# A change to a kernel

A Trainium2 kernel in raw Bass. Each change is traced through the code before it is run; then its result is given, and at the end why.

## The inputs

From the reference program:

~~~python
D_MODEL = 1024
BATCH = 1
SEQ = 512
DEPTH = 1
POOL_WINDOWS = (2, 4, 8, 16)
POOL_WIDTH = D_MODEL // 2
POOL_GROUP = POOL_WIDTH // len(POOL_WINDOWS)
HEAD_DIM = 64
N_HEADS = (D_MODEL // 2) // HEAD_DIM
N_KV_HEADS = 2
ATTN_WIDTH = N_HEADS * HEAD_DIM
KV_WIDTH = N_KV_HEADS * HEAD_DIM
WINDOW = 128
BLOCK = 128
ROPE_THETA = 500000.0
ROT_DIM = HEAD_DIM // 4
MIX_WIDTH = POOL_WIDTH + ATTN_WIDTH
IN_WIDTH = POOL_WIDTH + ATTN_WIDTH + 2 * KV_WIDTH
D_FF = 2816
EPS = 1e-6
NEG_INF = -1e30
NSA_HEADS = 8
NSA_KV_GROUPS = 2
NSA_GROUP = NSA_HEADS // NSA_KV_GROUPS
NSA_WIDTH = NSA_HEADS * HEAD_DIM
NSA_KV_WIDTH = NSA_KV_GROUPS * HEAD_DIM
CMP_BLOCK = 32
CMP_STRIDE = 16
CMP_SPAN = CMP_BLOCK // CMP_STRIDE
CMP_HIDDEN = 256
SLC_BLOCK = 64
SLC_RATIO = SLC_BLOCK // CMP_STRIDE
SLC_TOPK = 16
OVERLAP_W = (1, 2, 2, 2, 1)
WINDOW_2 = 512
WIN_QBLOCK = 128
REL_BUCKETS = 32
REL_MAX_DIST = 128
RWKV_HEADS = 8
RWKV_WIDTH = RWKV_HEADS * HEAD_DIM
LORA_W = 64
LORA_A = 64
def setup_inputs(seed=0):
    out = dict(first_inputs(seed))
    for name, value in second_inputs(seed + 1).items():
        if name != "x":
            out[name + "_2"] = value
    return out
def setup_inputs(seed=0):
    import zlib
    import numpy as np
    out = dict(_drawn_inputs(seed))
    spreads = {}
    factors = {'sinks': 6.346,
     'ffn2_post': 3.291,
     'q_norm_g_2': 8.0,
     'k_norm_g_2': 8.0,
     'cmp_pe_k_2': 8.0,
     'cmp_pe_v_2': 5.617,
     'rwkv_w2_2': 7.624,
     'rwkv_a0_2': 7.147,
     'rwkv_k_k_2': 24.587,
     'rwkv_k_a_2': 4.198,
     'rwkv_ln_g_2': 3.003,
     'rwkv_ln_b_2': 52.203,
     'conv_b_2': 8.0,
     'rel_bias_2': 7.447}
    for name, (base, spread) in spreads.items():
        noise = np.random.default_rng([zlib.crc32(name.encode()), seed]).standard_normal(out[name].shape)
        drawn = base * np.exp(spread * noise) if base else spread * noise
        out[name] = jnp.asarray(drawn.astype(out[name].dtype))
    for name, factor in factors.items():
        out[name] = (out[name] * factor).astype(out[name].dtype)
    return out
~~~

## The kernel

This version passes the check below. Parts that the changes do not touch are left out, as marked.

~~~python
import math
from contextlib import ExitStack
import concourse.bass as bass
from concourse import mybir
F32 = mybir.dt.float32
F32R = mybir.dt.float32r
I32 = mybir.dt.int32
ACT = mybir.ActivationFunctionType
ALU = mybir.AluOpType
AX_X = mybir.AxisListType.X
P = 128
S = 512
D = 1024
KD = D // P
NT = S // P
# ... lines 16 to 18 left out
NH = 8
HD = 64
C = 64
NCH = S // C
KAPPA = math.exp(-0.5)
CMP_H = 256
NCMP = S // 16 - 1
ROUND = 12582912.0
PI_BELOW = 3.1415925
RING = 4
# ... lines 29 to 33 left out
FIRST = {}
_n = 0
for _stage, _count in STREAM:
    FIRST[_stage] = _n
# ... lines 38 to 44 left out
COL = {}
_n = 0
for _name, _count in PARAMS:
    COL[_name] = _n
    _n += _count
# ... lines 50 to 57 stand in the diff
          ("ffn2_in", 1), ("ffn2_post", 1), ("nsa_in", 1), ("head", 7), ("kk", 4), ("gn", 4), ("conv_in", 1))
UPS = (("ffn1", KF), ("ffn2", KF))
OUTS = (("ffn1", KD), ("wout", KD), ("ffn2", KD))
FAMILIES = {
# ... lines 62 to 66 left out
    "a_ready": UPS + (("conv", KF),), "sq": OUTS, "acc": OUTS, "y_read": OUTS, "scaled": OUTS,
    "acc_zero": tuple((tag, 1) for tag, _ in OUTS),
# ... lines 69 to 75 stand in the diff
for _kind, _stages in FAMILIES.items():
    _n = 0
# ... lines 78 to 80 left out
def build(nc, x, positions, params, const, mix_const, w_pool, w_ffn1_gu, w_ffn1_down, w_in, w_out, w_ffn2_gu,
          w_ffn2_down, w_nsa, nsa_const, rel_bias, distance_code, cmp_pe, cmp_w1, cmp_w2,
          w_rwkv, rwkv_const, rwkv_w2a2, rwkv_g2, w_gates, w_merge, w_out_2, w_conv_up, w_conv_down, out):
    with ExitStack() as ctx:
        def sb(name, shape, dt=F32):
            return ctx.enter_context(nc.sbuf_tensor(name, shape, dt))
        sems = {}
        def sem(name):
            name = SHARED.get(name, (name, 0))[0]
            if name not in sems:
                sems[name] = ctx.enter_context(nc.semaphore(name))
            return sems[name]
        def nth(name, count):
            return sem(name), count + SHARED.get(name, (name, 0))[1]
# ... lines 95 to 102 stand in the diff
        x_place = ctx.enter_context(nc.sbuf_tensor("x_place", [P, KD * S], F32))
        prm = sb("prm", [P, NPARAM])
        cst = sb("cst", [P, 2, P])
        ident, ones = cst[:, 0, :], cst[:, 1, :]
# ... lines 107 to 110 left out
        sq = sb("sq", [P, 2, S])
        acc = sb("acc", [P, S])
        rstd = sb("rstd", [P, S])
        tmp = sb("tmp", [P, 2, S])
# ... lines 115 to 119 left out
        PC = sb("PC", [P, 4, NCH])
        bank = [ctx.enter_context(nc.psum_tensor(f"bank{i}", [P, S], F32)) for i in range(8)]
        with ExitStack() as scope:
            h_hi = scope.enter_context(nc.sbuf_tensor("h_hi", [P, KD, S], F32R))
# ... lines 124 to 129 stand in the diff
        with ExitStack() as scope:
            a_hi = scope.enter_context(nc.sbuf_tensor("a_hi", [P, KF, S], F32R))
            a_lo = scope.enter_context(nc.sbuf_tensor("a_lo", [P, KF, S], F32R))
        with ExitStack() as scope:
            x_tok = scope.enter_context(nc.sbuf_tensor("x_tok", [P, NT, D], F32))
        with ExitStack() as scope:
            def in_a(name, shape, dt=F32):
                return scope.enter_context(nc.sbuf_tensor(name, shape, dt))
# ... lines 138 to 151 left out
            PAD = 16
            win = in_a("win", [P, 2, PAD + S])
# ... lines 154 to 157 left out
        with ExitStack() as scope:
            with ExitStack() as early:
                def in_e(name, shape, dt=F32):
                    return early.enter_context(nc.sbuf_tensor(name, shape, dt))
                zn = in_e("zn", [P, 11, S])
# ... lines 163 to 168 stand in the diff
            toeplitz = in_a("toeplitz", [P, NH, S])
            qn = in_a("qn", [P, 4, S])
# ... lines 171 to 180 left out
            pe_in = in_a("pe_in", [P, 2, 16])
            hid = in_a("hid", [P, 2, 64])
            hid2 = in_a("hid2", [P, 2, 64])
            kcn = in_a("kcn", [P, 2 * NCMP])
            vct = in_a("vct", [NCMP, 2, HD])
# ... lines 186 to 191 stand in the diff
            return by_tile(x)[:, :, ::-1]
        def param(name, k=0):
            return prm[:, COL[name] + k:COL[name] + k + 1]
        with ExitStack() as scope:
# ... lines 196 to 208 stand in the diff
        with ExitStack() as scope:
            with ExitStack() as early:
                oA2 = early.enter_context(nc.sbuf_tensor("oA2", [P, 4, S], F32))
# ... lines 212 to 215 left out
        fill_dram = nc.dram_tensor("rwkv_and_gates", (P, NFILL * S), F32)
# ... lines 217 to 220 left out
        def _(sp):
            sp.dma_start(cst[:, :, :], const.rearrange("p (a b) -> p a b", a=2)).then_inc(sem("const_in"), 16)
# ... lines 223 to 228 left out
            def stream(c0, n, source, first=False):
                if first:
                    for u in range(RING):
                        load(u, u, source(u), first=True)
                with sp.Fori(1 if first else 0, n // RING) as i:
                    for u in range(RING):
                        load(i * RING + (c0 + u), (c0 + u) % RING, source(i * RING + u))
                for u in range(n - n % RING, n):
                    load(c0 + u, (c0 + u) % RING, source(u))
# ... lines 238 to 244 left out
            def whole(w):
                return lambda c: w[bass.ds(c, 1), :, :].rearrange("a p n -> (a p) n")
# ... lines 247 to 258 left out
            sp.dma_start(rel[0:32, :], rel_bias).then_inc(sem("nsa_small_in"), 16)
            sp.dma_start(code[:, :], distance_code).then_inc(sem("nsa_small_in"), 16)
            sp.dma_start(pe_in[:, :, :], cmp_pe.rearrange("v p j -> p v j")).then_inc(sem("nsa_small_in"), 16)
# ... lines 262 to 265 left out
            sp.dma_start(cw1[:, :, :], cmp_w1[0].rearrange("(j p) n -> p j n", p=P)).then_inc(sem("cw1_in"), 16)
            stream(FIRST["nsa"], 11, whole(w_nsa))
            sp.wait_ge(*nth("nsa_h_ready", KD))
            sp.dma_start(x_dram.ap(), xT[:, :, :].rearrange("p a b -> p (a b)")).then_inc(sem("x_out"), 16)
            sp.dma_start(rcs[:, :], rwkv_const[:, 2 * S:]).then_inc(sem("rwkv_small_in"), 16)
            sp.dma_start(mask4[:, :], rwkv_const[:, 0:S]).then_inc(sem("rwkv_small_in"), 16)
            sp.dma_start(reset[:, :], rwkv_const[:, S:2 * S]).then_inc(sem("rwkv_small_in"), 16)
# ... lines 273 to 291 stand in the diff
            sp.wait_ge(*nth("gn_gate", 4))
            sp.dma_start(xT[:, :, :].rearrange("p a b -> p (a b)"), x_dram.ap()).then_inc(sem("x_back"), 16)
            stream(FIRST["merge"] + RING, KD - RING, lambda c: whole(w_merge)(c + RING))
# ... lines 295 to 297 left out
            for n in range(NT):
                sp.wait_ge(*nth("out_copied", 2 * (n + 1)))
                sp.dma_start(out[0, n * P:(n + 1) * P, :],
                             yT[:, 2 * n:2 * n + 2, :].rearrange("p a b -> p (a b)")).then_inc(sem("out_done"), 16)
            sp.wait_ge(*nth("out_done", 16 * NT))
# ... lines 303 to 312 left out
                                        ALU.subtract).then_inc(sem("w_split"), 1)
            def stream(c0, n, first=False):
                if first:
                    for u in range(RING):
                        split(u, 0, u, first=True)
                with pool.Fori(1 if first else 0, n // RING) as i:
                    for u in range(RING):
                        v = c0 + u
                        split(i * RING + v, i + v // RING, v % RING)
                for u in range(n - n % RING, n):
                    v = c0 + u
                    split(v, v // RING, v % RING)
# ... lines 325 to 357 left out
        def _(pe):
# ... lines 359 to 379 left out
                            last.then_inc(sem("w_used"), 1)
# ... lines 381 to 393 left out
                            last.then_inc(sem("w_used"), 1)
# ... lines 395 to 509 left out
            def job_bank():
                if job[0] >= 2:
                    pe.wait_ge(*nth("nsa_read", job[0] - 1))
                job[0] += 1
                return bank[2 + (job[0] - 1) % 2]
# ... lines 515 to 524 stand in the diff
                b = job_bank()
                for n in range(NT):
# ... lines 527 to 549 left out
            for v in range(2):
                pe.wait_ge(*nth("head_rstd_used", v + 1))
                for g in range(2):
                    nc.tensor.matmul(job_bank()[:, :], dup2[g], zn[:, v, :], start=True, stop=True)\
                        .then_inc(sem("nsa_job"), 1)
# ... lines 555 to 571 stand in the diff
                b = job_bank()
# ... lines 573 to 581 left out
                else:
                    for g in range(2):
                        for h in range(2):
                            last = nc.tensor.matmul(b[0:NCMP, g * HD:(g + 1) * HD], hid[:, h, g * NCMP:(g + 1) * NCMP],
                                                    cw2[:, 1, h, 0:HD], start=(h == 0), stop=(h == 1),
                                                    skip_group_check=True)
# ... lines 588 to 650 left out
            for u, (n, g) in enumerate(units):
                if u + 1 < len(units):
# ... lines 653 to 663 stand in the diff
                elif step == 3:
                    pe.wait_ge(*nth("lora_read", m + 1))
                    pe.wait_ge(*nth("rw_square", m + 1))
                    nc.tensor.matmul(bank[3][:, :], head_ones2, sq[:, 0, :], start=True, stop=True)\
                        .then_inc(sem("rw_head_sum"), 1)
                    pe.wait_ge(*nth("rk_product", m + 1))
                    nc.tensor.matmul(bank[7][:, :], head_ones2, sq[:, 1, :], start=True, stop=True)\
# ... lines 671 to 701 stand in the diff
                                                   ident)
                    last.then_inc(sem("level_turned"), 1)
                for k in range(1, 6):
# ... lines 705 to 721 left out
                    for half in range(2):
                        for u in range(4):
                            last = nc.tensor.matmul(bank[2 if half else 6][:, u * P:(u + 1) * P], X[:, half, u, :],
# ... lines 725 to 731 stand in the diff
                                                mats[:, half, u, 2 * P:3 * P], Vt[:, n, 64 * e:64 * e + 64],
                                                start=True, stop=True, skip_group_check=True)
                    last.then_inc(sem("akv"), 1)
                for half in range(2):
                    pe.wait_ge(*nth("akv_read", 2 * m + half + 1))
                    pe.wait_ge(*nth("dt_ready", 12 * m + 10 + half + 1))
                    for u, (n, e) in enumerate(rounds[half]):
                        b = bank[1 if half else 5]
                        nc.tensor.matmul(b[:, u * P:u * P + HD], DT[:, half, u, :], AkV[:, half, u, :],
                                         start=True, stop=True, skip_group_check=True)
                        last = nc.tensor.matmul(b[:, u * P + HD:(u + 1) * P], DT[:, half, u, :],
# ... lines 743 to 749 stand in the diff
                        rows, at = slice(64 * e, 64 * e + 64), slice((u // 2) * P, (u // 2 + 1) * P)
                        y_at = slice(2 * P + at.start, 2 * P + at.stop)
                        U, G = UG[:, half, u, 0:HD], UG[:, half, u, HD:]
                        V = Vt[:, n, 64 * e:64 * e + 64]
                        nc.tensor.matmul(qy[rows, at], G, mats[:, half, u, P:2 * P], start=True, stop=True,
                                         skip_group_check=True)
                        nc.tensor.matmul(qy[rows, y_at], U, mats[:, half, u, P:2 * P], start=True, stop=False,
                                         skip_group_check=True)
                        nc.tensor.matmul(qy[rows, y_at], V, mats[:, half, u, 3 * P:], start=False, stop=True,
                                         skip_group_check=True)
                        at = slice((u // 2) * HD, (u // 2 + 1) * HD)
                        n_at = slice(P + at.start, P + at.stop)
                        for c in range(2):
# ... lines 763 to 765 left out
                            nc.tensor.matmul(mn[rows, at], UG[tok, half, u, HD:], B, start=True, stop=True,
                                             skip_group_check=True)
# ... lines 768 to 771 left out
                    last.then_inc(sem("chunk_terms"), 1)
# ... lines 773 to 811 left out
                chunk(c, c % RING, 4, 8, o_hi, o_lo, bank[b + 1][:, :], True, True, w0=0).then_inc(sem("w_used"), 1)
# ... lines 813 to 825 left out
        def _(act):
# ... lines 827 to 864 left out
            nc.scalar.activation(sin_t[:, :], ang[:, 0, :], ACT.Sin).then_inc(sem("sine"), 1)
            nc.scalar.activation(cos_t[:, :], ang[:, 2, :], ACT.Sin, bias=param("half_pi"), scale=-1.0)\
                .then_inc(sem("sine"), 1)
# ... lines 868 to 913 left out
            for m in range(11):
                act.wait_ge(*nth("w_used", FIRST["nsa"] + m + 1))
                nc.scalar.activation(zn[:, m, :], bank[4 + m % 4][:, :], ACT.Copy).then_inc(sem("zn_read"), 1)
# ... lines 917 to 919 left out
            filled = [0]
# ... lines 921 to 935 stand in the diff
                if i >= 2:
# ... lines 937 to 985 left out
            def nsa_copies(n, g, unit):
                items = 2 * (n + 1) + 1
                c0 = 2 * P * (unit % 2)
                for x in range(items):
# ... lines 990 to 993 left out
                    rows = 8 * n + 7 if x == items - 1 else P
                    nc.scalar.activation(p2T[0:rows, k % 2, :, :].rearrange("p h t -> p (h t)"),
                                         bank[4 + k % 2][0:rows, :], ACT.Copy).then_inc(sem("p2T_ready"), 1)
# ... lines 997 to 1001 left out
                if g == 1:
                    act.wait_ge(*nth("nsa_out_read", unit + 1))
                    act.dma_start(oA_dram.ap().rearrange("p (a b) -> p a b", a=4)[:, :, n * P:(n + 1) * P],
# ... lines 1005 to 1017 stand in the diff
                    nc.scalar.activation(SG[:, :], bank[3][:, :], ACT.Sigmoid, bias=param("w0", m))
                    nc.scalar.activation(RATE[:, :], bank[7][:, :], ACT.Sigmoid, bias=param("a0", m))\
                        .then_inc(sem("lora_read"), 1)
                elif step == 2:
# ... lines 1022 to 1028 stand in the diff
                    nc.scalar.activation(PREV[:, :], PREV[:, :], ACT.Exp, scale=-KAPPA).then_inc(sem("decays"), 1)
                    act.wait_ge(*nth("decays", 3 * m + 2))
                    nc.scalar.activation(INV[:, :], CUM[:, :], ACT.Exp, scale=KAPPA).then_inc(sem("decays"), 1)
                elif step == 5:
                    act.wait_ge(*nth("kk_sum", m + 1))
                    nc.scalar.activation(tmp[:, 0, :], tmp[:, 0, :], ACT.Ln, scale=65536.0).then_inc(sem("kk_ln"), 1)
                    act.wait_ge(*nth("kk_ln", m + 1))
                    nc.scalar.activation(tmp[:, 0, :], tmp[:, 0, :], ACT.Exp, bias=param("ln_256"), scale=-0.5)\
                        .then_inc(sem("kk_rstd"), 1)
            act.wait_ge(*nth("mixed_in", 2))
# ... lines 1039 to 1057 stand in the diff
                        .then_inc(sem("akv_read"), 1)
                for half in range(2):
# ... lines 1060 to 1065 stand in the diff
                nc.scalar.activation(g, g, ACT.Sigmoid).then_inc(sem("merge_gate"), 1)
            for m in range(4):
                act.wait_ge(*nth("gn_centred", m + 1))
                nc.scalar.activation(gn_work[m], yl[:, m, :], ACT.Square).then_inc(sem("gn_sq"), 1)
# ... lines 1070 to 1081 left out
        def _(dve):
# ... lines 1083 to 1140 left out
            def link(ins):
                step[0] += 1
                ins.then_inc(sem("angle_step"), 1)
                dve.wait_ge(*nth("angle_step", step[0]))
# ... lines 1145 to 1256 left out
            for v in range(2):
                nc.vector.tensor_copy(v2_tok[:, v, :, :].rearrange("p n c -> p (n c)"), job_bank()[:, :])\
                    .then_inc(sem("nsa_read"), 1)
            for v in range(2):
                for g in range(2):
# ... lines 1262 to 1264 left out
                    last.then_inc(sem("nsa_read"), 1)
            for a, b in ((0, S), (S, 5 * P)):
# ... lines 1267 to 1272 stand in the diff
                    .then_inc(sem("head_rstd_used"), 1)
# ... lines 1274 to 1278 left out
            for c in range(4):
                nc.vector.tensor_scalar(kd[:, c, :], job_bank()[:, :], param("k_norm"), -HD ** -0.5, ALU.mult,
                                        ALU.mult).then_inc(sem("nsa_read"), 1)
            chain = [0]
            def link(ins):
                chain[0] += 1
                ins.then_inc(sem("cmp_step"), 1)
                dve.wait_ge(*nth("cmp_step", chain[0]))
# ... lines 1287 to 1296 stand in the diff
                nc.vector.tensor_tensor(t, t, x, ALU.add).then_inc(sem("gelu_arg"), 1)
# ... lines 1298 to 1301 left out
                if v == 0:
                    nc.vector.tensor_copy(kcn[:, :], job_bank()[:, 0:w]).then_inc(sem("nsa_read"), 1)
# ... lines 1304 to 1307 left out
                else:
                    nc.vector.tensor_copy(vct[:, :, :].rearrange("n g d -> n (g d)"), job_bank()[0:NCMP, 0:2 * HD])\
                        .then_inc(sem("nsa_read"), 1)
# ... lines 1311 to 1333 left out
                def link(ins):
                    wstep[0] += 1
                    ins.then_inc(sem("nsa_weight_step"), 1)
                    dve.wait_ge(*nth("nsa_weight_step", wstep[0]))
# ... lines 1338 to 1359 left out
            def link(ins):
                steps[0] += 1
                ins.then_inc(sem("rw_step"), 1)
                dve.wait_ge(*nth("rw_step", steps[0]))
            def mix(j):
# ... lines 1365 to 1372 left out
                link(nc.vector.tensor_tensor(d[:, 1:], x[:, 0:S - 1], x[:, 1:], ALU.subtract))
                nc.vector.scalar_tensor_tensor(x, d, param("mu", c), x, ALU.mult, ALU.add)\
# ... lines 1375 to 1380 stand in the diff
                elif step == 2:
                    dve.wait_ge(*nth("lora_read", m + 1))
                    link(nc.vector.tensor_tensor_scan(CUM[:, :], reset[:, :], SG[:, :], 0.0, ALU.mult, ALU.add))
                    nc.vector.tensor_tensor(PREV[:, :], CUM[:, :], SG[:, :], ALU.subtract)\
                        .then_inc(sem("cumulative"), 1)
                    link(nc.vector.tensor_scalar(MOD[:, :], RATE[:, :], 1.0, param("k_a", m), ALU.subtract,
                                                 ALU.mult))
                    link(nc.vector.scalar_tensor_tensor(MOD[:, :], MOD[:, :], 1.0, k_, ALU.add, ALU.mult))
                    nc.vector.scalar_tensor_tensor(sq[:, 1, :], r_, param("r_k", m), MOD[:, :], ALU.mult, ALU.mult)\
                        .then_inc(sem("rk_product"), 1)
                elif step == 4:
                    dve.wait_ge(*nth("rw_head_sum", 2 * m + 2))
                    nc.vector.tensor_scalar(tmp[:, 0, :], bank[3][:, :], 1e-24, None, ALU.max)\
# ... lines 1394 to 1399 stand in the diff
                    rw_prepare(0, PREPARE_AT[j])
# ... lines 1401 to 1420 stand in the diff
                        link(nc.vector.tensor_tensor(mats[:, half, u, :], bank[u if half else 4 + u][:, :],
                                                     mask4[:, :], ALU.mult))
                    nc.vector.tensor_tensor(OT[:, half, :, :], mats[:, half, :, 0:P],
                                            level[0].unsqueeze(1).to_broadcast([P, 4, P]), ALU.mult)\
                        .then_inc(sem("level_start"), 1)
                    dve.wait_ge(*nth("level_start", 2 * m + half + 1))
                    nc.vector.tensor_tensor(DT[:, half, :, :], OT[:, half, :, :], eye, ALU.add)\
                        .then_inc(sem("dt_ready"), 1)
                for half in range(2):
                    dve.wait_ge(*nth("level_turned", 2 * m + half + 1))
# ... lines 1431 to 1436 stand in the diff
                            dve.wait_ge(*nth("level_d", 8 * m + 2 * (k - 1) + half + 1))
# ... lines 1438 to 1441 left out
                    for half in range(2):
                        dve.wait_ge(*nth("level_dt", 10 * m + 2 * (k - 1) + half + 1))
                        dve.wait_ge(*nth("dt_ready", 12 * m + 2 * (k - 1) + half + 1))
# ... lines 1445 to 1451 stand in the diff
                    qy = bank[2 if half else 6]
# ... lines 1453 to 1456 left out
                    for c in range(2):
                        mn = bank[c if half else 4 + c]
                        to = pin[:, 4 + m, at].rearrange("p (n c t) -> p c n t", n=2, c=2)[:, c, :, :]
                        nc.vector.tensor_tensor(to, pair_of(mn[:, 0:P]), eye2.unsqueeze(1).to_broadcast([P, 2, HD]),
                                                ALU.add)
                        to = pin[:, 8 + m, at].rearrange("p (n c t) -> p c n t", n=2, c=2)[:, c, :, :]
                        last = nc.vector.tensor_copy(to, pair_of(mn[:, P:2 * P]))
                    last.then_inc(sem("chunk_terms_read"), 1)
                dve.wait_ge(*nth("chunk_terms_read", 2 * m + 2))
            dve.wait_ge(*nth("rw_head_sum", 8))
            for c in range(NCH):
                at = slice(c * C, (c + 1) * C)
# ... lines 1469 to 1622 left out
    before, upto = (s // C == t // C) & (s < t), (s // C == t // C) & (s <= t)
# ... lines 1624 to 1628 left out
    part = lambda a, b: blocks(w2[:, a:b])
    merge = np.concatenate([blocks(one["w_proj_a_2"]), blocks(one["w_proj_b_2"])], 2)
# ... lines 1631 to 1644 left out
        w_merge=merge, w_out_2=blocks(one["w_out_2"]), w_conv_up=pairs(one["w_up_2"]),
# ... lines 1646 to 1662 left out
~~~

## The check

Each version is built for the chip and then run in the instruction-level simulator with its race detector on. The run must end, and the outputs must be finite and agree with the reference within bounds. A version can fail by a data race, a semaphore race, a deadlock, NaN or inf, wrong values, a read of memory that it has not written, or a refusal by the build. The simulator fills memory that was never written with NaN and refuses most reads of bytes that still belong to an earlier tile. The race detector takes semaphore waits and drains, with what follows from them, as order. Queue order serves between TensorE's matmuls and transposes, except in the row-tile case below; on another engine it does not order a compute instruction's write after an earlier compute instruction's read, whatever the distance. It also counts as data races, when nothing orders them, two engines on one PSUM bank and 32-partition quadrant, reads included; two matmuls from different row tiles of one tiling mode into one bank and quadrant; and two Pool instructions in which different Q7 cores both read or both write the same 16 partitions, the cores being counted from each operand's start partition. A wait on an engine's compute instruction covers its earlier compute instructions. Most reads of SBUF or PSUM bytes last written under another tensor's name are refused, padding included.

## Change 1, to the kernel above

~~~diff
--- before.py
+++ after.py
@@ -50,8 +50,8 @@
 NPARAM = _n
 RW_ORDER = (12, 13, 0, 4, 8, 1, 5, 9, 2, 6, 10, 3, 7, 11)
 RW_GROUPS = ((0, 2), (2, 5), (5, 8), (8, 11), (11, 14))
-PREPARE_AT = {4: 1, 5: 2, 6: 3, 8: 4, 9: 5}
-NFILL = 14 + 2 * KD
+PREPARE_AT = {4: 1, 5: 2, 7: 4, 10: 6}
+NFILL, LATE = 14 + 2 * KD, 7
 NUNIT = 2 * NT
 NORMS = (("ffn1", KD), ("mix", KD), ("pool", 4), ("attn", 4), ("ffn2", KD), ("nsa", KD), ("conv", KD))
 RSQRTS = (("ffn1_in", 1), ("ffn1_post", 1), ("mix_in", 1), ("pool_in", 1), ("attn_in", 1), ("wout_post", 1),
@@ -69,7 +69,7 @@
     "scores": (("swa", 2 * NUNIT), ("nsa", 10 * NUNIT)), "masked": (("swa", 4 * NUNIT), ("nsa", 10 * NUNIT)),
     "exp": (("swa", 4 * NUNIT), ("nsa", 12 * NUNIT)), "turned": (("swa", NUNIT), ("nsa", 0)),
     "out_read": (("swa", NUNIT), ("nsa", NUNIT)),
-    "step": (("sinks", 1), ("angle", 10), ("sine", 1), ("rot", 12), ("win", 23), ("swa", 2 * NUNIT), ("cmp", 11),
+    "step": (("sinks", 1), ("angle", 10), ("sine", 1), ("rot", 12), ("win", 23), ("swa", 2 * NUNIT), ("cmp", 7),
              ("nsa_weight", 2 * NUNIT + 2), ("rw", 0)),
 }
 SHARED = {}
@@ -95,8 +95,8 @@
         with ExitStack() as scope:
             xT = scope.enter_context(nc.sbuf_tensor("xT", [P, KD, S], F32))
         with ExitStack() as scope:
-            KK, MOD, SG, RATE, CUM, UPTO = (scope.enter_context(nc.sbuf_tensor(n, [P, S], F32))
-                                            for n in ("KK", "MOD", "SG", "RATE", "CUM", "UPTO"))
+            KK0, MOD0, SG, RATE, CUM, UPTO = (scope.enter_context(nc.sbuf_tensor(n, [P, S], F32))
+                                            for n in ("KK0", "MOD0", "SG", "RATE", "CUM", "UPTO"))
             UG = scope.enter_context(nc.sbuf_tensor("UG", [P, 2, 4, P], F32))
         with ExitStack() as scope:
             stage = scope.enter_context(nc.sbuf_tensor("stage", [P, 8, S], F32))
@@ -124,6 +124,12 @@
             h_lo = scope.enter_context(nc.sbuf_tensor("h_lo", [P, KD, S], F32R))
         with ExitStack() as scope:
             yT = scope.enter_context(nc.sbuf_tensor("yT", [P, KD, S], F32))
+        def rw_pair_set(place, name, KK, MOD):
+            return [KK, MOD, place("AR" + name, [P, NT, 2, P])] + [place(n + name, [P, NT, P])
+                                                                   for n in ("At", "Bt", "Kt", "Vt")]
+        with ExitStack() as scope:
+            in_h = lambda name, shape: scope.enter_context(nc.sbuf_tensor(name, shape, F32))
+            odd_set = rw_pair_set(in_h, "1", in_h("KK1", [P, S]), in_h("MOD1", [P, S]))
         with ExitStack() as scope:
             gates = scope.enter_context(nc.sbuf_tensor("gates", [P, 2 * KD, S], F32))
         hole = ctx.enter_context(nc.sbuf_tensor("hole", [P, 2 * KD * S], F32))
@@ -163,6 +169,8 @@
                 pair = in_e("pair", [P, 2, 2, S // 2])
                 code = in_e("code", [33, 5 * P])
                 rv = in_e("rv", [NH, 5 * P])
+            cmp_blocks = [zn[:, a:a + 2, :].rearrange("p a b -> p (a b)")[:, 0:32 * NCMP]
+                          .rearrange("p (j g b) -> p j g b", j=16, g=2) for a in (4, 2)]
             E = in_a("E", [P, 2, 8, S])
             with ExitStack() as early:
                 cw1 = early.enter_context(nc.sbuf_tensor("cw1", [P, 16, CMP_H], F32))
@@ -186,6 +194,8 @@
             gate_tok = in_a("gate_tok", [P, NT, 24])
             Ec = in_a("Ec", [P, 2, 4, 32])
             stat = in_a("stat", [P, 2, 3, 12])
+        def fill_bank(f):
+            return 4 + f % 4 if f < 14 else 7 if f < NFILL - LATE else (0, 1, 2, 4, 5, 6, 7)[f - NFILL + LATE]
         def by_tile(x):
             return x.rearrange("p (n t) -> p n t", n=NT)
         def reverse(x):
@@ -196,13 +206,13 @@
             pin = in_a("pin", [P, 14, S])
             yl = in_a("yl", [P, 4, S])
             bonus = in_a("bonus", [P, 4, S])
-            AR = in_a("AR", [P, NT, 2, P])
-            At, Bt, Kt, Vt = (in_a(n, [P, NT, P]) for n in ("At", "Bt", "Kt", "Vt"))
+            pair_sets = [rw_pair_set(in_a, "0", KK0, MOD0), odd_set]
+            with ExitStack() as early:
+                late_stage = early.enter_context(nc.sbuf_tensor("late_stage", [P, LATE, S], F32))
             mats = in_a("mats", [P, 2, 4, 4 * P])
             Dm, DT, X, OT = (in_a(n, [P, 2, 4, P]) for n in ("Dm", "DT", "X", "OT"))
         g2 = UG[:, 0, :, :].rearrange("p a b -> p (a b)")
         PREV, INV = SG, CUM
-        Bh, Kh = KK, MOD
         gn_work = [sq[:, 0, :], sq[:, 1, :], tmp[:, 0, :], tmp[:, 1, :]]
         mask4, reset = rstd, acc
         state = sq[:, :, 0:4 * HD].rearrange("p s (m i) -> p s m i", m=4)
@@ -273,19 +283,21 @@
             sp.dma_start(w2a2[:, :], rwkv_w2a2).then_inc(sem("rwkv_small_in"), 16)
             stream(FIRST["rwkv"], 14, whole(w_rwkv))
             stream(FIRST["gates"], 2 * KD, whole(w_gates))
-            stream(FIRST["merge"], RING, whole(w_merge))
             sp.wait_ge(*nth("oA_out", 16 * NT))
-            sp.wait_ge(*nth("fill_out0", 16 * 16))
-            sp.wait_ge(*nth("fill_out1", 14 * 16))
+            for group in range(2):
+                sp.wait_ge(*nth(f"fill_out{group}", 16 * sum(f // 4 % 2 == group for f in range(NFILL - LATE))))
             for i, (a, b) in enumerate(RW_GROUPS):
                 c = RW_ORDER[a]
                 to = pin[:, 12:14, :] if i == 0 else pin[:, c:12:4, :]
                 sp.dma_start(to, fill_dram.ap()[:, a * S:b * S].rearrange("p (a b) -> p a b", b=S))\
                     .then_inc(sem(f"pin_in{i}"), 16)
+            stream(FIRST["merge"], RING, whole(w_merge))
+            sp.wait_ge(*nth("chunk_terms", 8))
+            sp.dma_start(g2, rwkv_g2).then_inc(sem("g2_in"), 16)
+            sp.wait_ge(*nth("chunk_terms_read", 8))
+            sp.wait_ge(*nth("fill_late", 16 * LATE))
             sp.dma_start(gates[:, :, :].rearrange("p a b -> p (a b)"), fill_dram.ap()[:, 14 * S:])\
                 .then_inc(sem("gates_in"), 16)
-            sp.wait_ge(*nth("chunk_terms", 8))
-            sp.dma_start(g2, rwkv_g2).then_inc(sem("g2_in"), 16)
             sp.wait_ge(*nth("walk_read", 2 * (NCH - 1)))
             sp.dma_start(oA2[:, :, :].rearrange("p a b -> p (a b)"), oA_dram.ap()).then_inc(sem("oA_in"), 16)
             sp.wait_ge(*nth("x_out", 16))
@@ -515,10 +527,10 @@
             filled = [0]
             def fill(n=1):
                 for f in range(filled[0], filled[0] + n):
-                    if f >= 4:
+                    if 4 <= f <= NFILL - LATE:
                         pe.wait_ge(*nth("fill_read", f - 3 if f < 14 else f))
                     chunk(FIRST["rwkv"] + f, (FIRST["rwkv"] + f) % RING, 0, KD, h_hi, h_lo,
-                          bank[4 + f % 4 if f < 14 else 7][:, :], True, True).then_inc(sem("w_used"), 1)
+                          bank[fill_bank(f)][:, :], True, True).then_inc(sem("w_used"), 1)
                 filled[0] += n
             pe.wait_ge(*nth("zn_read", 11))
             for v in range(2):
@@ -555,17 +567,13 @@
                 fill()
             for v in range(2):
                 pe.wait_ge(*nth("cw1_in", 16 * (v + 1)))
-                pe.wait_ge(*nth("nsa_read", 4 + 2 * v))
+                pe.wait_ge(*nth("blocks_ready", 2 * v + 2))
                 b = job_bank()
                 for h in range(2):
                     for j in range(16):
-                        nc.tensor.matmul(b[:, h * 64:h * 64 + 2 * NCMP], cw1[:, j, h * P:(h + 1) * P],
-                                         pair[:, v, :, j:j + 8 * NCMP - 7:8], start=(j == 0), stop=(j == 15),
-                                         skip_group_check=True)
-                    for j in range(16):
-                        last = nc.tensor.matmul(b[:, h * 64 + 2 * NCMP:h * 64 + 2 * NCMP + 1],
-                                                cw1[:, j, h * P:(h + 1) * P], pe_in[:, v, j:j + 1], start=(j == 0),
-                                                stop=(j == 15), skip_group_check=True)
+                        last = nc.tensor.matmul(b[:, h * 64:h * 64 + 2 * NCMP], cw1[:, j, h * P:(h + 1) * P],
+                                                cmp_blocks[v][:, j, :, :], start=(j == 0), stop=(j == 15),
+                                                skip_group_check=True)
                 last.then_inc(sem("nsa_job"), 1)
                 fill()
                 pe.wait_ge(*nth("gelu", v + 1))
@@ -653,11 +661,14 @@
                     nsa_scores(*units[u + 1], u + 1)
                 fill()
                 nsa_weigh(n, g, u)
-                fill()
+                if u == 6:
+                    fill()
             def rw_prepare(m, step):
                 cols = slice(m * P, (m + 1) * P)
                 if step == 1:
                     pe.wait_ge(*nth("lora_in", 1))
+                    if m:
+                        pe.wait_ge(*nth("level_start", 2 * m))
                     nc.tensor.matmul(bank[3][:, :], w2a2[0:64, cols], pin[0:64, 12, :], start=True, stop=True)
                     nc.tensor.matmul(bank[7][:, :], w2a2[64:128, cols], pin[64:128, 12, :], start=True, stop=True)\
                         .then_inc(sem("lora"), 1)
@@ -671,31 +682,47 @@
                         .then_inc(sem("rw_head_sum"), 1)
             pe.wait_ge(*nth("rwkv_small_in", 4 * 16))
             for step in range(1, 6):
+                fill(2 if step < 3 else 1)
                 rw_prepare(0, step)
+            rounds = [[(2 * half + i, e) for i in range(2) for e in range(2)] for half in range(2)]
+            def rw_scores(m, half):
+                Bh, Kh, AR = pair_sets[m % 2][:3]
+                for u, (n, e) in enumerate(rounds[half]):
+                    b = bank[u if half else 4 + u]
+                    rows = slice(64 * e, 64 * e + 64)
+                    rhs = AR[rows, n, :, :].rearrange("p a t -> p (a t)")
+                    nc.tensor.matmul(b[:, 0:2 * P], Bh[rows, n * P:(n + 1) * P], rhs, start=True, stop=True,
+                                     skip_group_check=True)
+                    nc.tensor.matmul(b[:, 2 * P:], Kh[rows, n * P:(n + 1) * P], rhs, start=True, stop=True,
+                                     skip_group_check=True).then_inc(sem("rw_scores"), 1)
+            def rw_turn(m, part):
+                Bh, Kh, AR = pair_sets[m % 2][:3]
+                if part == 0:
+                    pe.wait_ge(*nth("hats", 4 * (m + 1)))
+                    pe.wait_ge(*nth("bonus_done", m + 1))
+                srcs = (AR[:, :, 0, :], by_tile(Bh[:, :]), by_tile(Kh[:, :]), by_tile(pin[:, 8 + m, :]))
+                for i in range(2 * part, 2 * part + 2):
+                    if part:
+                        pe.wait_ge(*nth("rw_tok", 4 * m + i - 1))
+                    for n in range(NT):
+                        last = nc.tensor.transpose(bank[3 + 4 * (i % 2)][:, n * P:(n + 1) * P], srcs[i][:, n, :],
+                                                   ident)
+                    last.then_inc(sem("rw_turned"), 1)
+            rw_turn(0, 0)
             for m in range(4):
-                rounds = [[(2 * half + i, e) for i in range(2) for e in range(2)] for half in range(2)]
-                pe.wait_ge(*nth("hats", 4 * (m + 1)))
-                pe.wait_ge(*nth("bonus_done", m + 1))
+                At, Bt, Kt, Vt = pair_sets[m % 2][3:]
+                if m:
+                    pe.wait_ge(*nth("chunk_terms_read", 2 * m - 1))
+                else:
+                    rw_turn(0, 1)
+                pe.wait_ge(*nth("rw_tok", 4 * (m + 1)))
+                rw_scores(m, 0)
                 if m:
                     pe.wait_ge(*nth("chunk_terms_read", 2 * m))
-                def scores(half):
-                    for u, (n, e) in enumerate(rounds[half]):
-                        b = bank[u if half else 4 + u]
-                        rows = slice(64 * e, 64 * e + 64)
-                        rhs = AR[rows, n, :, :].rearrange("p a t -> p (a t)")
-                        nc.tensor.matmul(b[:, 0:2 * P], Bh[rows, n * P:(n + 1) * P], rhs, start=True, stop=True,
-                                         skip_group_check=True)
-                        nc.tensor.matmul(b[:, 2 * P:], Kh[rows, n * P:(n + 1) * P], rhs, start=True, stop=True,
-                                         skip_group_check=True).then_inc(sem("rw_scores"), 1)
-                scores(0)
-                for b, src in enumerate((AR[:, :, 0, :], by_tile(Bh[:, :]), by_tile(Kh[:, :]),
-                                         by_tile(pin[:, 8 + m, :]))):
-                    for n in range(NT):
-                        last = nc.tensor.transpose(bank[b][:, n * P:(n + 1) * P], src[:, n, :], ident)
-                    last.then_inc(sem("rw_turned"), 1)
-                pe.wait_ge(*nth("rw_tok", 4 * (m + 1)))
-                scores(1)
+                rw_scores(m, 1)
                 for half in range(2):
+                    if m < 3 and half == 1:
+                        rw_prepare(m + 1, 1)
                     pe.wait_ge(*nth("level_start", 2 * m + half + 1))
                     for u in range(4):
                         last = nc.tensor.transpose(bank[0 if half else 4][:, u * P:(u + 1) * P], OT[:, half, u, :],
@@ -725,7 +752,7 @@
                                                     DT[:, half, u, :], start=True, stop=True, skip_group_check=True)
                         last.then_inc(sem("level_dt"), 1)
                     if m < 3:
-                        rw_prepare(m + 1, k)
+                        rw_prepare(m + 1, k + 1)
                 for half in range(2):
                     for u, (n, e) in enumerate(rounds[half]):
                         last = nc.tensor.matmul(bank[0 if half else 4][:, u * HD:(u + 1) * HD],
@@ -743,7 +770,11 @@
                                                 At[:, n, 64 * e:64 * e + 64], start=True, stop=True,
                                                 skip_group_check=True)
                     last.then_inc(sem("ug"), 1)
+                if m < 3:
+                    rw_turn(m + 1, 0)
                 for half in range(2):
+                    if m < 3 and half == 1:
+                        rw_turn(m + 1, 1)
                     pe.wait_ge(*nth("ug_read", 2 * m + half + 1))
                     qy = bank[2 if half else 6]
                     for u, (n, e) in enumerate(rounds[half]):
@@ -921,15 +952,16 @@
             def fill_out(n=1):
                 for f in range(filled[0], filled[0] + n):
                     act.wait_ge(*nth("w_used", FIRST["rwkv"] + f + 1))
+                    late = f - NFILL + LATE
                     if f == 0:
                         act.wait_ge(*nth("x_out", 16))
-                    elif f >= 8 and f % 4 == 0:
+                    elif f >= 8 and f % 4 == 0 and late < 0:
                         act.wait_ge(*nth(f"fill_out{f // 4 % 2}", 64 * (f // 8)))
-                    nc.scalar.activation(stage[:, f % 8, :], bank[4 + f % 4 if f < 14 else 7][:, :], ACT.Copy)\
-                        .then_inc(sem("fill_read"), 1)
+                    place = stage[:, f % 8, :] if late < 0 else late_stage[:, late, :]
+                    nc.scalar.activation(place, bank[fill_bank(f)][:, :], ACT.Copy).then_inc(sem("fill_read"), 1)
                     act.wait_ge(*nth("fill_read", f + 1))
-                    act.dma_start(fill_dram.ap()[:, f * S:(f + 1) * S], stage[:, f % 8, :])\
-                        .then_inc(sem(f"fill_out{f // 4 % 2}"), 16)
+                    act.dma_start(fill_dram.ap()[:, f * S:(f + 1) * S], place)\
+                        .then_inc(sem("fill_late" if late >= 0 else f"fill_out{f // 4 % 2}"), 16)
                 filled[0] += n
             def head_rms(i, width=S):
                 act.wait_ge(*nth("head_sum", i + 1))
@@ -1005,13 +1037,12 @@
                                   oA[:, :, n * P:(n + 1) * P]).then_inc(sem("oA_out"), 16)
             nsa_exps(*units[0], 0)
             for u, (n, g) in enumerate(units):
-                if u:
+                if u == 7:
                     fill_out()
                 if u + 1 < len(units):
                     nsa_exps(*units[u + 1], u + 1)
                 fill_out()
                 nsa_copies(n, g, u)
-            fill_out()
             def rw_prepare(m, step):
                 if step == 1:
                     act.wait_ge(*nth("lora", m + 1))
@@ -1022,7 +1053,7 @@
                     act.wait_ge(*nth("kk", m + 1))
                     if m:
                         act.wait_ge(*nth("rw_head_sum", 2 * m))
-                    nc.scalar.activation(sq[:, 0, :], KK[:, :], ACT.Square).then_inc(sem("rw_square"), 1)
+                    nc.scalar.activation(sq[:, 0, :], pair_sets[m % 2][0][:, :], ACT.Square).then_inc(sem("rw_square"), 1)
                 elif step == 3:
                     act.wait_ge(*nth("cumulative", m + 1))
                     nc.scalar.activation(UPTO[:, :], CUM[:, :], ACT.Exp, scale=-KAPPA).then_inc(sem("decays"), 1)
@@ -1039,19 +1070,26 @@
             nc.scalar.activation(pin[:, 13, :], pin[:, 13, :], ACT.Sigmoid).then_inc(sem("gate_in"), 1)
             nc.scalar.activation(pin[0:64, 12, :], pin[0:64, 12, :], ACT.Tanh).then_inc(sem("lora_in"), 1)
             for step in range(1, 6):
+                fill_out(2 if step < 3 else 1)
                 rw_prepare(0, step)
             flat = lambda x: x.rearrange("p a b -> p (a b)")
+            def rw_turned(m, part):
+                for i in range(2 * part, 2 * part + 2):
+                    act.wait_ge(*nth("rw_turned", 4 * m + i + 1))
+                    nc.scalar.activation(flat(pair_sets[m % 2][3 + i][:, :, :]), bank[3 + 4 * (i % 2)][:, :],
+                                         ACT.Copy).then_inc(sem("rw_tok"), 1)
+            rw_turned(0, 0)
+            rw_turned(0, 1)
             for m in range(4):
-                for b, to in enumerate((At, Bt, Kt, Vt)):
-                    act.wait_ge(*nth("rw_turned", 4 * m + b + 1))
-                    nc.scalar.activation(flat(to[:, :, :]), bank[b][:, :], ACT.Copy).then_inc(sem("rw_tok"), 1)
+                if m < 3:
+                    rw_prepare(m + 1, 1)
                 for k in range(1, 6):
                     for half in range(2):
                         act.wait_ge(*nth("level_x", 10 * m + 2 * (k - 1) + half + 1))
                         nc.scalar.activation(flat(X[:, half, :, :]), bank[0 if half else 4][:, :], ACT.Copy)\
                             .then_inc(sem("level_x_read"), 1)
                     if m < 3:
-                        rw_prepare(m + 1, k)
+                        rw_prepare(m + 1, k + 1)
                 for half in range(2):
                     act.wait_ge(*nth("akv", 2 * m + half + 1))
                     nc.scalar.activation(flat(AkV[:, half, :, :]), bank[0 if half else 4][:, 0:4 * HD], ACT.Copy)\
@@ -1060,6 +1098,9 @@
                     act.wait_ge(*nth("ug", 2 * m + half + 1))
                     nc.scalar.activation(flat(UG[:, half, :, :]), bank[1 if half else 5][:, :], ACT.Copy)\
                         .then_inc(sem("ug_read"), 1)
+                if m < 3:
+                    rw_turned(m + 1, 0)
+                    rw_turned(m + 1, 1)
             act.wait_ge(*nth("gates_in", 16))
             for i in range(4):
                 g = flat(gates[:, 4 * i:4 * i + 4, :])
@@ -1267,6 +1308,15 @@
                 nc.vector.tensor_copy(rv[:, a:b], job_bank()[0:NH, 0:b - a]).then_inc(sem("nsa_read"), 1)
             nc.vector.tensor_copy(gate_tok[:, :, :].rearrange("p n c -> p (n c)"), job_bank()[:, 0:NT * 24])\
                 .then_inc(sem("nsa_read"), 1)
+            for v in range(2):
+                dve.wait_ge(*nth("nsa_read", 6))
+                for half in range(2):
+                    at = slice(8 * half, 8 * half + 8)
+                    nc.vector.tensor_tensor(
+                        cmp_blocks[v][:, at, :, :],
+                        pair[:, v, :, :].rearrange("p g (b j) -> p j g b", j=8)[:, :, :, half:half + NCMP],
+                        pe_in[:, v, at].unsqueeze(2).unsqueeze(3).to_broadcast([P, 8, 2, NCMP]), ALU.add)\
+                        .then_inc(sem("blocks_ready"), 1)
             for i in range(2):
                 dve.wait_ge(*nth("head_rstd", i + 1))
                 nc.vector.tensor_tensor(zn[:, i, :], zn[:, i, :], tmp[:, i, :], ALU.mult)\
@@ -1287,10 +1337,8 @@
             for v in range(2):
                 w = 2 * NCMP
                 b = job_bank()[:, 0:2 * 64].rearrange("p (h c) -> p h c", h=2)
-                nc.vector.tensor_copy(hid2[:, :, 0:w + 1], b[:, :, 0:w + 1]).then_inc(sem("nsa_read"), 1)
+                nc.vector.tensor_copy(hid[:, :, 0:w], b[:, :, 0:w]).then_inc(sem("nsa_read"), 1)
                 dve.wait_ge(*nth("nsa_read", job[0]))
-                for h in range(2):
-                    link(nc.vector.tensor_scalar(hid[:, h, 0:w], hid2[:, h, 0:w], hid2[:, h, w:w + 1], None, ALU.add))
                 x, t = hid[:, :, 0:w], hid2[:, :, 0:w]
                 link(nc.vector.tensor_tensor(t, x, x, ALU.mult))
                 link(nc.vector.scalar_tensor_tensor(t, t, 0.044715, x, ALU.mult, ALU.mult))
@@ -1375,6 +1423,7 @@
                     .then_inc(sem("mixed_in"), 1)
             def rw_prepare(m, step):
                 r_, k_, v_ = pin[:, m, :], pin[:, 4 + m, :], pin[:, 8 + m, :]
+                KK, MOD, AR = pair_sets[m % 2][:3]
                 if step == 1:
                     dve.wait_ge(*nth("mixed_in", 3 * m + 5))
                     nc.vector.tensor_scalar(KK[:, :], k_, param("k_k", m), None, ALU.mult).then_inc(sem("kk"), 1)
@@ -1394,6 +1443,19 @@
                         .then_inc(sem("kk_sum"), 1)
                     nc.vector.tensor_tensor(bonus[:, m, :], bank[7][:, :], v_, ALU.mult)\
                         .then_inc(sem("bonus_done"), 1)
+                elif step == 6:
+                    dve.wait_ge(*nth("decays", 3 * (m + 1)))
+                    dve.wait_ge(*nth("kk_rstd", m + 1))
+                    link(nc.vector.tensor_tensor(KK[:, :], KK[:, :], tmp[:, 0, :], ALU.mult))
+                    link(nc.vector.scalar_tensor_tensor(AR[:, :, 0, :], by_tile(KK[:, :]), -1.0, by_tile(PREV[:, :]),
+                                                        ALU.mult, ALU.mult))
+                    nc.vector.tensor_tensor(AR[:, :, 1, :], by_tile(r_), by_tile(UPTO[:, :]), ALU.mult)\
+                        .then_inc(sem("hats"), 1)
+                    link(nc.vector.tensor_tensor(KK[:, :], KK[:, :], RATE[:, :], ALU.mult))
+                    nc.vector.tensor_tensor(KK[:, :], KK[:, :], INV[:, :], ALU.mult).then_inc(sem("hats"), 1)
+                    nc.vector.tensor_tensor(MOD[:, :], MOD[:, :], INV[:, :], ALU.mult).then_inc(sem("hats"), 1)
+                    nc.vector.tensor_copy(PC[:, m, :], UPTO[:, C - 1::C]).then_inc(sem("hats"), 1)
+                    dve.wait_ge(*nth("hats", 4 * (m + 1)))
             for j in range(14):
                 mix(j)
                 if j in PREPARE_AT:
@@ -1401,20 +1463,9 @@
             wide = lambda b: b[:, :].rearrange("p (u t) -> p u t", u=4)
             eye = ident.unsqueeze(1).to_broadcast([P, 4, P])
             dve.wait_ge(*nth("mixed_in", 14))
+            dve.wait_ge(*nth("fill_late", 16 * LATE))
             for m in range(4):
-                r_ = pin[:, m, :]
-                dve.wait_ge(*nth("decays", 3 * (m + 1)))
-                dve.wait_ge(*nth("kk_rstd", m + 1))
-                link(nc.vector.tensor_tensor(KK[:, :], KK[:, :], tmp[:, 0, :], ALU.mult))
-                link(nc.vector.scalar_tensor_tensor(AR[:, :, 0, :], by_tile(KK[:, :]), -1.0, by_tile(PREV[:, :]),
-                                                    ALU.mult, ALU.mult))
-                nc.vector.tensor_tensor(AR[:, :, 1, :], by_tile(r_), by_tile(UPTO[:, :]), ALU.mult)\
-                    .then_inc(sem("hats"), 1)
-                link(nc.vector.tensor_tensor(KK[:, :], KK[:, :], RATE[:, :], ALU.mult))
-                nc.vector.tensor_tensor(Bh[:, :], KK[:, :], INV[:, :], ALU.mult).then_inc(sem("hats"), 1)
-                nc.vector.tensor_tensor(Kh[:, :], MOD[:, :], INV[:, :], ALU.mult).then_inc(sem("hats"), 1)
-                nc.vector.tensor_copy(PC[:, m, :], UPTO[:, C - 1::C]).then_inc(sem("hats"), 1)
-                dve.wait_ge(*nth("hats", 4 * (m + 1)))
+                AR = pair_sets[m % 2][2]
                 for half in range(2):
                     for u in range(4):
                         dve.wait_ge(*nth("rw_scores", 8 * m + 4 * half + u + 1))
@@ -1431,6 +1482,8 @@
                     dve.wait_ge(*nth("dt_ready", 12 * m + half + 1))
                     nc.vector.tensor_tensor(Dm[:, half, :, :], wide(bank[0 if half else 4]), eye, ALU.add)\
                         .then_inc(sem("d_ready"), 1)
+                if m < 3:
+                    rw_prepare(m + 1, 1)
                 for k in range(1, 6):
                     if k < 5:
                         for half in range(2):
@@ -1445,7 +1498,7 @@
                         nc.vector.tensor_tensor(DT[:, half, :, :], DT[:, half, :, :], wide(bank[2 if half else 6]),
                                                 ALU.add).then_inc(sem("dt_ready"), 1)
                     if m < 3:
-                        rw_prepare(m + 1, k)
+                        rw_prepare(m + 1, k + 1)
                 for half in range(2):
                     dve.wait_ge(*nth("chunk_terms", 2 * m + half + 1))
                     at = slice(half * 2 * P, (half + 1) * 2 * P)
~~~

### Trace

1. Hunks, in order.
 - Constants: PREPARE_AT becomes {4:1, 5:2, 7:4, 10:6}; NFILL = 30, LATE = 7; "cmp" steps 11 to 7.
 - Allocation: KK0/MOD0 replace KK/MOD, an odd_set is placed over a reused region, late_stage is placed under mats and the rest, and cmp_blocks is a view of zn.
 - fill_bank: 4+f%4 for f<14, 7 for 14..22, then (0,1,2,4,5,6,7) for 23..29.
 - SP: the group waits are computed, the merge stream moves after the pin loads, and the gates load moves after chunk_terms_read and fill_late.
 - PE: new fill wait, the cmp matmul reads cmp_blocks, one fill per NSA unit plus one at u == 6, seven fills between rw_prepare steps, and rw_scores/rw_turn split.
 - ACT: fill_out is matched to that, late fills go to late_stage, and rw_turned is split.
 - DVE: blocks_ready, the gelu without two links, step 6 in rw_prepare, and a fill_late wait.

2. Fill counts. PE before the units leaves filled at 14, as the old 14 + 2*8 = 30 implies. The unit loop now gives 8 + 1 = 9, which is f = 14..22. The steps give 2, 2, 1, 1, 1 = 7, which is f = 23..29. ACT gives 8 plus the one at u == 7 = 9, then 7. The two sides agree, and so does the SP sum over f < 23: group 0 holds f = 0-3, 8-11, 16-19 (12) and group 1 holds 4-7, 12-15, 20-22 (11). Group totals match the incs.

3. Do PE and ACT block each other around u = 6, 7? PE issues f=20, weigh(6), f=21, then f=22, weigh(7). ACT issues f=20, copies(6), then at u = 7 f=21, then f=22, copies(7). f=22 on PE waits fill_read 22, which is ACT's f=21, issued after copies(6). PE does weigh(6) before that, so no cycle appears in the printed lines.

4. The late fills, one by one. `if 4 <= f <= NFILL - LATE` is 4..23, so f=23 waits fill_read 23 (all bank-7 reads through f=22), and f=24..29 have no wait on their bank. Each must be ordered by something else. f=23, 24 go to banks 0 and 1 right after the NSA loop. Who read those last? The NSA scores readers in lines left out; PE's nsa_weigh(7) must have taken the exponentials of unit 7, but its lines are not printed, so this stays open and is not used.

5. f=25 and f=26 (banks 2, 4) come after rw_prepare(0, 1), whose `pe.wait_ge(*nth("lora_in", 1))` covers ACT's tanh, which follows ACT's wait for mixed_in 2, which DVE signals after its NSA work. So NSA reads of banks 2, 4, 5 and 6 by ACT and DVE are all before. f=27 (bank 5) and f=28 (bank 6) inherit this. These four close.

6. f=29, bank 7. PE's order from the loop `fill(2 if step < 3 else 1)` then `rw_prepare(0, step)`:
 - step 1: f=23, 24; lora into banks 3 and 7.
 - step 2: f=25, 26; no PE work printed.
 - step 3: f=27; wait lora_read 1 and rw_square 1; head sum into bank 3; wait rk_product 1; `nc.tensor.matmul(bank[7][:, :], head_ones2, sq[:, 1, :], ...)` with rw_head_sum.
 - step 4: f=28 into bank 6.
 - step 5: f=29 into bank 7, since 29-30+7 = 6 and the tuple's entry 6 is 7.
The head sum in bank 7 is read by DVE in step 4: `nc.vector.tensor_tensor(bonus[:, m, :], bank[7][:, :], v_, ALU.mult)`, which then increments bonus_done. Does PE wait for bonus_done 1 before f=29?

7. The only PE wait on bonus_done is in rw_turn part 0, called as `rw_turn(0, 0)` after the whole step loop. f=29 exceeds 23, so it has no fill_read wait. The chunk's own waits are for split weights: those lines are left out, but the weights come from SP loads and Pool splits, paced by w_used of older chunks. Chunk 29's slot was freed by f=25, already issued. SP finishes the gates stream before anything that depends on DVE's bonus. No printed route leads from DVE's step 4 into that chain.

8. Could ACT carry the order? PE's last ACT waits before f=29 are lora_read 1 and rw_square 1, both before kk_sum. ACT's step 5 waits kk_sum, but PE waits for nothing after that. Does DVE order itself after f=29 instead? DVE step 4 waits rw_head_sum 2, which PE gave before f=28; the fill_late wait stands after all 14 mixes. So neither direction is ordered.

9. In time: rk_product is set in DVE's step 2 at j = 5. DVE then runs mix(6) and mix(7) before step 4, since PREPARE_AT has 7:4. PE meanwhile needs only its head sum, f=28 and then f=29. The write to bank 7 can well land before or during the read, over all four quadrants (128 partitions). The Trainium skill's PSUM page says that a TensorE write and a VectorE read on one bank and quadrant at once is a collision that the hardware does not stall; the check counts an unordered pair as a data race.

10. Other places, briefly. cmp_blocks: 16*2*31 = 992 of 1024 elements of two zn rows; the source index for half 1 is b+1 with j, matching the old j+8 columns for j = 8..15. pe_in broadcast agrees in shape [P, 8, 2, 31]. The PE wait blocks_ready 2v+2 covers both halves. Who last reads zn rows 2..5 lies partly in left-out lines.

11. cmp steps: two links per v vanish, 4 in all, 11 - 4 = 7. This agrees.

12. late_stage shares bytes with mats and its neighbours: DVE's `dve.wait_ge(*nth("fill_late", 16 * LATE))` stands before the first mats write, and odd_set is first written in rw_prepare(1, 1), later still. ACT's first late_stage write follows mixed_in 2. Closed.

13. Main loop: rw_prepare(m+1, 1) on PE writes banks 3 and 7 after level_start 2(m+1), where the m+1 scores in bank 3 (half 1, u = 3) have been read; bank 7 by half 0 likewise. Step 4's bank-7 read there is followed by rw_turn, which waits bonus_done m+2. So in the loop the same hazard is guarded; only the prologue's f=29 is not.

14. Weighing. No cycle was found that would stop the run first. The bank-7 write by f=29 against DVE's bonus read has no order in either direction, and is met in the pair-0 prologue, before outputs could be compared. If left unflagged it would spoil bonus values. The forecast is a data race on PSUM bank 7; the remaining doubt is a wait inside the left-out chunk lines.

Verdict before the run: it fails with a data race (chance of passing: 12 in 100).

### Result

The version failed with a data race.

~~~text
PsumBankConflict: PSUM bank conflict (core 0): PE WRITE(bank7) and the earlier DVE READ(bank7) both use PSUM bank 7, partitions 0-31, and nothing orders them: the earlier instruction is DVE instruction #898 and engine PE is only synchronized with DVE instructions through #890.
Prior Instruction I-11243 : DVE TensorTensor out=[dt.float32@bonus_set:[[2048, 128], [1, 512]]] in=[dt.float32@bank7_set:[[512, 128], [1, 512]], dt.float32@pin_set+4096:[[7168, 128], [1, 512]]] op=AluOpType.mult  update:S[bonus_done]++1
Current Instruction I-6185 :  PE Matmult wait:S[w_split]>=195 out=[dt.float32@bank7_set:[[512, 128], [1, 512]]] in=[dt.float32r@h_hi_set:[[4096, 128], [1, 512]], dt.float32r@w_hi_set+2048:[[4096, 128], [1, 128]]] start_tensor_calc=True stop_tensor_calc=False tile_size=(128, 128) tile_position=(0, 0) 
~~~

## Trying a fix

Steps 6 to 9 of the trace found it. DVE instruction #898 is the bonus product of step 4 for pair 0. The PE write waiting for w_split 195 is f=29 in bank 7, and PE knows DVE only through #890. PE must wait for bonus_done 1 before that fill.

~~~diff
--- before.py
+++ after.py
@@ -683,4 +683,6 @@
             pe.wait_ge(*nth("rwkv_small_in", 4 * 16))
             for step in range(1, 6):
+                if step == 5:
+                    pe.wait_ge(*nth("bonus_done", 1))
                 fill(2 if step < 3 else 1)
                 rw_prepare(0, step)
~~~

The wait orders f=29 after the DVE read of bank 7. It adds no cycle: DVE reaches that read after mix(7) and needs only rw_head_sum 2, which PE gives in step 3, and the pin loads precede the merge stream. ACT copies f=29 before kk_rstd, so the later hats wait covers bank 7 again. The remaining risk is a second fault in the pair loop or around left-out readers of zn. Chance of passing: 77 in 100.

The patched version passed the check.

It was not run on a chip. The run bears out the missing wait and shows no second fault. The patch cures the fault with one order. It gives up letting f = 29's matmuls run beside DVE's mix(6), mix(7) and the bonus product; f = 23 to 28 keep their places. The same wait could stand inside `fill`, at f == NFILL - 1.

## Why change 1 failed

The rule stands in the check and in the Trainium skill's PSUM page: a TensorE write and a VectorE read of one bank and quadrant at the same time collide, with an error and mostly wrong read data; the check reports the pair when nothing orders it. Before the change every fill was issued before the prologue, and PE waited for `bonus_done` ahead of its next bank-7 write. A chip would be exposed to the fault (not run), and an early write would also replace the head sum.

The trace in hindsight. The forecast was right. Steps 6 to 8 decided it and hold. Step 13 is false in "the m+1 scores in bank 3": `level_start` 2(m+1) counts pair m's halves, so those are pair m's scores. Step 12 is false in "mats and its neighbours", and step 1 in "under mats and the rest": `late_stage` takes 7 * 512 * 4 = 14336 bytes per partition, which fit in the 16384 of `mats`, allocated next. Steps 4, 7 and 10 rested partly on left-out lines. The message settles step 14's doubt about a wait inside the chunk lines. The patched version keeps f = 23 and 24 in banks 0 and 1, so step 4's doubt raised no fault in that run.

To carry over. When fills are moved in among other steps that use the same PSUM banks, check for each fill that its write is ordered against every other engine's access to that bank and quadrant, reads included, by a direct wait or through other waits. A wait placed after the loop does not cover writes inside it.
